# A change to a kernel

A Trainium2 kernel in Tile. Each change is traced through the code before it is run; then its result is given, and at the end why.

## The inputs

From the reference program:

~~~python
D_MODEL = 1024
BATCH = 1
SEQ = 256
DEPTH = 2
GRID_W = 64
CTX_LEN = 256
N_MIXERS = 4
MIX_RET, MIX_NAT, MIX_POOL, MIX_SWA = 0, 1, 2, 3
N_RET = len(range(MIX_RET, DEPTH, N_MIXERS))
N_NAT = len(range(MIX_NAT, DEPTH, N_MIXERS))
N_POOL = len(range(MIX_POOL, DEPTH, N_MIXERS))
N_SWA = len(range(MIX_SWA, DEPTH, N_MIXERS))
EPS = 1e-6
NEG_INF = -1e30
ROPE_BASE = 10000.0
FFN_HIDDEN = 2816
RET_HEADS = 4
RET_QK_DIM = D_MODEL // RET_HEADS
RET_V_DIM = 2 * RET_QK_DIM
RET_CHUNK = 128
NAT_HEADS = 16
NAT_HEAD_DIM = D_MODEL // NAT_HEADS
NAT_KH = 8
NAT_KW = 16
POOL_WINDOWS = (2, 4, 8, 16)
POOL_GROUPS = len(POOL_WINDOWS)
POOL_GROUP_DIM = D_MODEL // POOL_GROUPS
SWA_Q_HEADS = 16
SWA_KV_HEADS = 4
SWA_HEAD_DIM = D_MODEL // SWA_Q_HEADS
SWA_WINDOW = 128
SWA_BLOCK = 128
RMS_EPS = 1e-6
Q_BLOCK = 128
NEG_INF_2 = -1e30
T5_BUCKETS = 32
T5_MAX_EXACT = T5_BUCKETS // 2
T5_MAX_DISTANCE = 1024
DIFF_HEADS = 4
DIFF_HEAD_DIM = 64
MOBA_HEADS = 4
MOBA_HEAD_DIM = 128
def setup_inputs(seed=0):
    out = dict(first_inputs(seed))
    for name, value in second_inputs(seed + 1).items():
        if name != "x":
            out[name + "_2"] = value
    return out
def setup_inputs(seed=0):
    import zlib
    import numpy as np
    out = dict(_drawn_inputs(seed))
    spreads = {}
    factors = {'norm_g': 3.723,
     'ret_gn_g': 8.0,
     'nat_rpb': 8.0,
     'mla_q_norm_2': 5.756,
     'mla_kv_norm_2': 2.858}
    for name, (base, spread) in spreads.items():
        noise = np.random.default_rng([zlib.crc32(name.encode()), seed]).standard_normal(out[name].shape)
        drawn = base * np.exp(spread * noise) if base else spread * noise
        out[name] = jnp.asarray(drawn.astype(out[name].dtype))
    for name, factor in factors.items():
        out[name] = (out[name] * factor).astype(out[name].dtype)
    return out
~~~

## The kernel

This version passes the check below. Parts that the changes do not touch are left out, as marked.

~~~python
import math
from contextlib import ExitStack
from functools import partial
from types import SimpleNamespace
import numpy as np
import concourse.bass as bass
from concourse import mybir
F32 = mybir.dt.float32
F32R = mybir.dt.float32r
BF = mybir.dt.bfloat16
I32 = mybir.dt.int32
AF = mybir.ActivationFunctionType
OP = mybir.AluOpType
AX = mybir.AxisListType
D = 1024
NK = 8
FH = 22
EPS = 1e-6
NEG = -1e30
NSLOT = 71
LAM_INIT = [0.8 - 0.6 * math.exp(-0.3 * l) for l in range(2)]
class _Nop:
    def __getattr__(self, name):
        return self
    def __call__(self, *a, **k):
        return self
    def __getitem__(self, i):
        return self
    def __iter__(self):
        return iter(())
NOP = _Nop()
class _Pinned:
    def __init__(self, tc, engine):
        self.tc, self.engine = tc, engine
    def __getattr__(self, name):
        f = getattr(self.engine, name)
        def g(*a, **k):
            return self.tc.keep_in_program_order(f(*a, **k))
        return g
class Pipe:
    def __init__(self):
        self.units = []
        self.pending = []
        self.spacing = 1
        self.credit = 1.0
    def add(self, stages):
        self.units.append(list(stages))
    def tick(self):
        if self.pending and self.credit >= 1 and self.pending[0][1]():
            self.add(self.pending.pop(0)[0])
            self.credit -= 1
        self.credit = min(self.credit + 1.0 / self.spacing, 1.5)
        for u in self.units:
            f = u.pop(0)
            if f:
                f()
        self.units = [u for u in self.units if u]
        return bool(self.units or self.pending)
class Prog:
    def __init__(self, nc, tc, ctx, io, plan):
        self.io = io
        self.tc = tc
        self.rec = plan is None
        self.plan = [] if plan is None else plan
        if self.rec:
            self.nc = self.pinned = NOP
        else:
            self.nc = nc
            self.pinned = SimpleNamespace(vector=_Pinned(tc, nc.vector), scalar=_Pinned(tc, nc.scalar),
                                          tensor=_Pinned(tc, nc.tensor), gpsimd=nc.gpsimd, sync=nc.sync)
            pool = lambda n, b, **k: ctx.enter_context(tc.tile_pool(name=n, bufs=b, **k))
            self.cpool = pool("const", 1)
            self.spool = pool("slots", 1)
            self.wst = pool("wst", 3)
            self.wsp = pool("wsp", 4)
            self.mst = pool("mst", 2)
            self.junkp = pool("junk", 1)
            self.sm = pool("small", 3)
            self.pp = pool("psum", 8, space=bass.MemoryType.PSUM)
            self.dpool = pool("dram", 1, space=bass.MemoryType.DRAM)
        self.free_slots = list(range(NSLOT))
        self.where = {}
        self.nget = self.ndma = self.nsplit = 0
        self.staged = {}
        self.ready = {}
        self.bg = []
        self.tail256 = False
        self.acc = self.acc_last = None
    def const(self, name, shape, dt=F32):
        if self.rec:
            return NOP
        return self.cpool.tile(shape, dt, name=name)
    def small(self, n, dt=F32):
        if self.rec:
            return NOP
        return self.sm.tile([128, n], dt, name=f"sm{n}")
    def psum(self):
        if self.rec:
            return NOP
        return self.pp.tile([128, 512], F32, name="ps")
    def slot(self, dt=F32):
        if self.rec:
            return NOP
        i = self.free_slots.pop(0)
        t = self.spool.tile([128, 512], dt, name=f"s{i}")
        self.where[id(t)] = (i, t)
        return t
    def rslot(self):
        return self.slot(F32R)
    def free(self, *ts):
        if self.rec:
            return
        for t in ts:
            i, _ = self.where.pop(id(t))
            self.free_slots.append(i)
    STAGE = 3
    SPLIT = 4
    def _dma_to(self, n):
        while self.ndma < min(n, len(self.plan)):
            ap, a, b, _ = self.plan[self.ndma]
            t = self.wst.tile([128, 1024], F32, name="wst")
            v = t[:, :a * b].rearrange("p (a b) -> p a b", a=a)
            self.nc.sync.dma_start(v, ap)
            self.staged[self.ndma] = v
            self.ndma += 1
    def ensure(self, n):
        if self.rec:
            return
        n = min(self.nget + n, len(self.plan))
        while self.nsplit < n:
            i = self.nsplit
            if self.plan[i][3]:
                if i > self.nget:
                    break
                self._dma_to(i + 1)
                self.ready[i] = self.staged.pop(i)
                self.nsplit += 1
                continue
            self._dma_to(i + 1)
            v = self.staged.pop(i)
            a, b = self.plan[i][1:3]
            h = self.wsp.tile([128, 1024], F32R, name="wh")
            l = self.wsp.tile([128, 1024], F32R, name="wl")
            h = h[:, :a * b].rearrange("p (a b) -> p a b", a=a)
            l = l[:, :a * b].rearrange("p (a b) -> p a b", a=a)
            self.nc.scalar.activation(h, v, AF.Copy)
            self.nc.vector.tensor_sub(l, v, h.bitcast(F32))
            self.ready[i] = (h, l)
            self.nsplit += 1
            self._dma_to(self.nsplit + self.STAGE)
    def get(self, ap, a, b, raw=False, ahead=2):
        if self.rec:
            self.plan.append((ap, a, b, raw))
            return (NOP, NOP)
        assert self.plan[self.nget][1:] == (a, b, raw), (self.nget, a, b)
        self.ensure(1 if raw else 1 + ahead)
        r = self.ready.pop(self.nget)
        self.nget += 1
        if self.bg and not raw and ahead:
            self.bg.pop(0)()
        return r
    def drain_bg(self):
        while self.bg:
            self.bg.pop(0)()
    def mm3(self, out, w, x, start, stop):
        mm = self.nc.tensor.matmul
        mm(out, w[0], x[0], start=start, stop=False)
        mm(out, w[0], x[1], start=False, stop=False)
        mm(out, w[1], x[0], start=False, stop=stop)
    def gemm(self, out, w, xs, k0=0, nk=None, first=True, last=True):
        nk = nk or len(xs)
        for i in range(nk):
            self.mm3(out, (w[0][:, i], w[1][:, i]), xs[k0 + i],
                     first and i == 0, last and i == nk - 1)
    def lead(self, src, halves, mm):
        for i, hv in enumerate(halves):
            src.stats(hv)
            src.bcast(hv)
            for k in range(NK):
                src.make(k, hv)
                if i + 1 < len(halves):
                    if k == 3:
                        src.stats(halves[i + 1])
# ... lines 184 to 187 left out
    def group(self, chunks, halves, src):
        accs = [self.psum() for _ in chunks]
        def mm(k, hv):
            _, a, b = hv
            hi, lo = src.x[k]
            for p, w in zip(accs, chunks):
                self.mm3(p[:, a:b], (w[0][:, k], w[1][:, k]), (hi[:, a:b], lo[:, a:b]), k == 0, k == NK - 1)
        self.lead(src, halves, mm)
        return src.x, accs
    def tail(self, halves, steps, src):
        for f in steps(halves[0]):
            f()
        s = steps(halves[1])
        for i, f in enumerate(s):
            f()
            if i == (0 if len(s) == 3 else 1):
                src.stats(halves[0])
            if i == (1 if len(s) == 3 else 2):
                src.bcast(halves[0])
                src.make(0, halves[0])
                src.make(1, halves[0])
    def split(self, hi, lo, src, scale=None):
        nc = self.nc
        if scale is None:
            nc.scalar.activation(hi, src, AF.Copy)
            nc.vector.tensor_sub(lo, src, hi.bitcast(F32))
        else:
            nc.scalar.activation(hi, src, AF.Copy, scale=scale)
            nc.vector.scalar_tensor_tensor(lo, src, scale, hi.bitcast(F32), op0=OP.mult, op1=OP.subtract)
    def st_add(self, src, a, b, last=False):
        nc = self.nc
        if self.acc is None:
            self.acc = self.slot()
            nc.scalar.activation(self.acc[:, a:b], src, AF.Square)
        else:
            sq = self.slot()
            nc.scalar.activation(sq[:, a:b], src, AF.Square)
            if last:
                self.acc_last = sq
            else:
                nc.vector.tensor_add(self.acc[:, a:b], self.acc[:, a:b], sq[:, a:b])
                self.free(sq)
    def pow_rstd(self, out, src, n, inv):
        self.nc.vector.tensor_scalar(out, src, inv, EPS, op0=OP.mult, op1=OP.add)
        self.nc.gpsimd.tensor_tensor(out, out, self.mhalf[:, :n], op=OP.pow)
    def st_rstd(self, a, b, last=True):
        nt = (b - a) // 128
        r = self.small(4)
        def sums(x):
            ps = self.psum()
            for t in range(nt):
                self.nc.tensor.matmul(ps[:, t:t + 1], x[:, a + t * 128:a + (t + 1) * 128], self.ones[:, :1],
                                      start=True, stop=True)
            return ps[:, :nt]
        if self.acc_last is None:
# ... lines 243 to 249 left out
        if last:
            self.free(*[x for x in (self.acc, self.acc_last) if x is not None])
            self.acc = self.acc_last = None
        return r
    def bcast(self, r, nt):
        rb = self.psum()
        for t in range(nt):
            self.nc.tensor.matmul(rb[:, t * 128:(t + 1) * 128], r[:, t:t + 1].to_broadcast([128, 128]),
                                  self.ident, start=True, stop=True)
        return rb
    def ada(self, l, j, halves):
        prog, nc = self, self.nc
        T = halves[-1][2]
        class Src:
            def __init__(self):
                self.x = [None] * NK
                self.r, self.rb, self.done = {}, {}, set()
                self.tiles = []
            def stats(self, hv):
                v, a, b = hv
                if v not in self.r:
                    self.r[v] = prog.st_rstd(a, b, b == T)
            def bcast(self, hv):
                v, a, b = hv
                if v not in self.rb:
                    self.rb[v] = prog.bcast(self.r[v], (b - a) // 128)
            def make(self, k, hv):
                v, a, b = hv
                if (k, v) in self.done:
                    return
                self.done.add((k, v))
                if self.x[k] is None:
                    self.x[k] = prog.rslot(), prog.rslot()
                    self.tiles.extend(self.x[k])
                    self.x[k] = tuple(t[:, :T] for t in self.x[k])
                hi, lo = self.x[k]
                u = prog.slot()
                gs, sh = prog.mp(l, j, 1, k, v), prog.mp(l, j, 0, k, v)
                nc.vector.scalar_tensor_tensor(u[:, a:b], prog.h[k][:, a:b], gs, self.rb[v][:, :b - a],
                                               op0=OP.mult, op1=OP.mult)
                nc.scalar.activation(hi[:, a:b], u[:, a:b], AF.Identity, bias=sh)
                nc.vector.scalar_tensor_tensor(lo[:, a:b], u[:, a:b], sh, hi.bitcast(F32)[:, a:b],
                                               op0=OP.add, op1=OP.subtract)
                prog.free(u)
        return Src()
    def mp(self, l, j, kind, k, v):
        return self.P[l][:, 3 * j + kind, k, v:v + 1]
    def mod_tiles(self, l, group):
        j = group // 3
        nv = 2 if l == 0 or group in (0, 1, 2, 3, 4) else 1
        out = [(l, group, k, nv) for k in range(NK)]
        return out
    def queue_mod(self, groups):
        if self.rec:
            return
        tiles = [x for l, g in groups for x in self.mod_tiles(l, g)]
        state = {"next": 0, "st": {}}
        def dma(n):
            while state["next"] < min(n, len(tiles)):
                l, g, k, nv = tiles[state["next"]]
                t = self.mst.tile([128, 1024], F32, name="mst")
                self.nc.sync.dma_start(t, self.io["wm"][l, g * NK + k])
                state["st"][state["next"]] = t
                state["next"] += 1
        def one(i):
            def f():
                dma(i + 2)
                l, g, k, nv = tiles[i]
                t = state["st"].pop(i)
                for v in range(nv):
                    junk = self.junkp.tile([128, 1024], BF, name="junk")
                    self.pinned.vector.scalar_tensor_tensor(
                        junk, t, 1.0, self.sb[:, v], op0=OP.mult, op1=OP.mult,
                        accum_out=self.P[l][:, g, k, v:v + 1])
                if k == NK - 1:
                    self.mod_params(l, g, nv)
            return f
        self.bg += [one(i) for i in range(len(tiles))]
    def mod_params(self, l, g, nv):
        nc = self.nc
        p = self.P[l][:, g, :, :nv]
        nc.vector.tensor_add(p, p, self.bm[:, l, g, :].unsqueeze(2).to_broadcast([128, NK, nv]))
        j, kind = divmod(g, 3)
        if kind == 1:
            nc.vector.scalar_tensor_tensor(p, p, 1.0, self.ng[:, l, j, :].unsqueeze(2).to_broadcast([128, NK, nv]),
                                           op0=OP.add, op1=OP.mult)
        elif kind == 2 and j != 1:
            nc.vector.tensor_scalar(p, p, 0.5, None, op0=OP.mult)
    def ffn(self, l, f, j, halves, src, nxt, hook=None):
        nc, io = self.nc, self.io
        T = halves[-1][2]
        G = []
# ... lines 342 to 361 left out
        for m in range(2, FH):
# ... lines 363 to 368 left out
            evac(*ab)
            if T == 256 and m in hook:
                hook[m]()
        self.free(*src.tiles)
        parts = ((0, 8), (8, 8), (16, 6))
        for m in range(NK - 1 if T == 512 else NK):
# ... lines 375 to 378 left out
            if m == NK - 1:
                self.ensure(3)
            self.residual(l, j, m, p, halves, True)
            if m == 1 and hook and T == 512:
                hook()
            if m >= 1 and T == 256:
                src = src2 = nxt() if m == 1 else src2
                for k in range(m + 1):
                    src.make(k)
        if T == 512:
# ... lines 389 to 391 left out
            def steps(hv):
                _, a, b = hv
                g = [(t[0][:, a:b], t[1][:, a:b]) for t in G]
                def step(w, k0, n):
                    def fn():
                        self.gemm(p[:, a:b], w, g, k0, n, k0 == 0, k0 == 16)
                        if k0 == 16:
                            self.residual(l, j, m, p, [hv], True)
                    return fn
                return [step(w, k0, n) for w, (k0, n) in zip(ws, parts)]
            src = nxt()
            self.tail(halves, steps, src)
            self.ensure(1)
        if T == 512:
            self.free(*[t for g in G for t in g])
# ... lines 407 to 409 left out
    def residual(self, l, j, m, p, halves, stats):
        for v, a, b in halves:
            self.nc.vector.scalar_tensor_tensor(self.h[m][:, a:b], p[:, a:b], self.mp(l, j, 2, m, v),
                                                self.h[m][:, a:b], op0=OP.mult, op1=OP.add)
        if stats:
            a, b = halves[0][1], halves[-1][2]
            self.st_add(self.h[m][:, a:b], a, b, m == NK - 1 and b - a == 256 and self.tail256)
    def ret_tables(self):
        nc, io = self.pinned, self.io
        d, z, s, t = (self.small(8) for _ in range(4)) if not self.rec else (NOP,) * 4
        lg = self.const("lg", [128, 8])
        w = [self.const(f"lgw{i}", [128, 8]) for i in range(5)]
# ... lines 422 to 443 left out
        for h in range(4):
            f, b = slice(h, h + 1), slice(4 + h, 5 + h)
            row = []
            for jt in range(2):
                x = dif[:, jt * 256:jt * 256 + 256]
# ... lines 449 to 455 left out
                self.free(u)
                row.append(tab)
            tabs.append(row)
        self.free(dif)
        self.tabs = tabs
    def ret(self, l, j, src, nxt):
        nc, io = self.nc, self.io
        HV = [(0, 0, 256), (1, 256, 512)]
# ... lines 464 to 469 left out
        H = [dict() for _ in range(4)]
# ... lines 471 to 488 left out
        def qk(h):
# ... lines 490 to 493 left out
            else:
                ps = []
                for i in range(2):
# ... lines 497 to 500 left out
                    if i == 0:
                        H[h]["q"] = rope(ps[0], ps[1], 1.0)
            if "q" not in H[h]:
                H[h]["q"] = rope(ps[0], ps[1], 1.0)
            H[h]["k"] = rope(ps[2], ps[3], 1.0 / 16)
        def tokmajor(i, h):
            ps = [self.psum() for _ in range(4)]
            for c in range(4):
                w = self.get(io["rvg"][i, h, :, 2 * c:2 * c + 2], 2, 512)
                for n in range(2):
                    k = 2 * c + n
                    for t in range(4):
                        x = xs[k] if not self.rec else (NOP, NOP)
                        ts = slice(t * 128, t * 128 + 128)
                        self.mm3(ps[t], (x[0][:, ts], x[1][:, ts]), (w[0][:, n], w[1][:, n]), k == 0, k == NK - 1)
            return ps
        def v(h):
            H[h]["v"] = []
            for p in tokmajor(0, h):
                hi, lo = self.rslot(), self.rslot()
                self.split(hi, lo, p)
                H[h]["v"].append((hi, lo))
        def g(h):
            H[h]["g"] = []
            for p in tokmajor(1, h):
                t = self.slot()
                nc.scalar.activation(t, p, AF.Silu)
                H[h]["g"].append(t)
        def scores(h):
            H[h]["a"] = []
            for jt in range(4):
# ... lines 532 to 534 left out
                for d in range(2):
                    kk, qq = H[h]["k"][d], H[h]["q"][d]
                    self.mm3(p[:, :n], (kk[0][:, js], kk[1][:, js]), (qq[0][:, :n], qq[1][:, :n]), d == 0, d == 1)
                tab = tabs[h][jt % 2] if not self.rec else NOP
                s, hi, lo = self.slot(), self.rslot(), self.rslot()
                nc.vector.tensor_mul(s[:, :n], p[:, :n], tab[:, 256:] if jt < 2 else tab)
# ... lines 541 to 545 left out
        def o(h):
# ... lines 547 to 550 left out
            for it in range(4):
                p = self.psum()
                jts = range(4) if it < 2 else (2, 3)
                for n, jt in enumerate(jts):
                    A, V = H[h]["a"][jt], H[h]["v"][jt]
# ... lines 556 to 569 left out
        def tr(h):
            H[h]["yT"] = []
            for d in range(4):
                p = self.psum()
                for it in range(4):
                    nc.tensor.transpose(p[:, it * 128:it * 128 + 128], H[h]["y"][it][:, d * 128:d * 128 + 128],
                                        self.ident)
                hi, lo = self.rslot(), self.rslot()
                self.split(hi, lo, p, gn[:, 4 * h + d:4 * h + d + 1])
                H[h]["yT"].append((hi, lo))
            self.free(*H[h]["y"])
        nsrc = []
        def out(h):
            def part(w, m, hv, stats):
                a, b = hv[0][1], hv[-1][2]
                n = m % 2
                p = self.psum()
                self.gemm(p[:, a:b], (w[0][:, 4 * n:4 * n + 4], w[1][:, 4 * n:4 * n + 4]),
                          [(t[0][:, a:b], t[1][:, a:b]) for t in H[h]["yT"]])
                self.residual(l, j, m, p, hv, stats)
# ... lines 590 to 617 left out
    def nat(self, l, j, src, nxt):
        nc, io = self.nc, self.io
        LC = [(0, 0, 256), (1, 256, 512)]
# ... lines 621 to 624 left out
        V = [[] for _ in range(4)]
        def vout(n, ps):
            for t in range(4):
                hi, lo = self.rslot(), self.rslot()
                self.split(hi, lo, ps[t])
                V[t].append((hi, lo))
        def vmm(ps, t, k, w, i):
            ts = slice(t * 128, t * 128 + 128)
            self.mm3(ps[t], (xs[k][0][:, ts], xs[k][1][:, ts]), (w[0][:, i], w[1][:, i]), k == 0, k == NK - 1)
        ps = [self.psum() for _ in range(4)]
        ws = [self.get(io["nv"][0, :, 2 * c:2 * c + 2], 2, 512, ahead=0) for c in range(4)]
        def mm(k, hv):
            for t in (0, 1) if hv[0] == 0 else (2, 3):
                vmm(ps, t, k, ws[k // 2], k % 2)
# ... lines 639 to 649 left out
        def proj_k(p):
            w = self.get(io["nqk"][1, p], NK, 128)
            a = self.psum()
            self.gemm(a, w, xs)
            hi, lo = self.rslot(), self.rslot()
            self.split(hi, lo, a)
            Kt[p] = (hi, lo)
        def proj_q(p):
            w = self.get(io["nqk"][0, p], NK, 128)
            a = self.psum()
            self.gemm(a[:, :256], w, [(x[0][:, :256], x[1][:, :256]) for x in xs])
            Q[p] = [self.rslot(), self.rslot()]
            for i, t in enumerate(Q[p]):
                r, z = slice(64 * i, 64 * i + 64), slice(64 - 64 * i, 128 - 64 * i)
                nc.gpsimd.memset(t.bitcast(F32)[z], 0.0)
                self.split(t[r, :256], t[r, 256:], a[r, :256], 0.125)
# ... lines 666 to 735 left out
        def wo(k):
            for a, w in zip(acc, ws):
                self.mm3(a[:, :256], (w[0][:, k], w[1][:, k]), (O[k][:, :256], O[k][:, 256:]), k == 0, k == NK - 1)
# ... lines 739 to 752 left out
        L = [(0, 0, 256)]
# ... lines 754 to 764 left out
    def prep2(self):
# ... lines 766 to 774 left out
        rv = self.dpool.tile([8, 384], F32, name="rv") if not self.rec else NOP
# ... lines 776 to 803 left out
        MAGIC = 12582912.0
# ... lines 805 to 845 left out
    def prep2_bias(self):
        nc = self.pinned
        anti, rows = self.bias_rows
        self.bias = []
        for i, u in enumerate(rows):
            t, ps = self.slot(), self.psum()
            nc.tensor.matmul(ps, anti[:, :128], u, start=True, stop=True)
            nc.vector.tensor_copy(t, ps)
            self.free(u)
            self.bias += [t[:, :256], t[:, 256:]]
        self.free(anti)
        self.bias += [self.tri[:, :256]] * 8 if not self.rec else [NOP] * 8
    def pair(self):
        t = self.rslot()
        self.pairs.append(t)
        return t[:, :256], t[:, 256:]
# ... lines 862 to 868 left out
            def stats(self, hv):
                pass
            bcast = stats
            def make(self, k, hv):
                hsrc(k)
                g = prog.n2[:, l, n, k:k + 1]
                hi, lo = self.x[k] = prog.pair()
                h = prog.h[k][:, :256]
                nc.scalar.activation(hi, h, AF.Copy, scale=g)
                nc.vector.scalar_tensor_tensor(lo, h, g, hi.bitcast(F32), op0=OP.mult, op1=OP.subtract)
                prog.st_add(h, 0, 256)
            def rstd(self):
                return prog.st_rstd(0, 256)
            def settle(self):
                pass
# ... lines 884 to 890 left out
            def stats(self, hv):
                pass
# ... lines 893 to 922 left out
            def settle(self):
                rb = prog.bcast(self.r1, 2)
                for k in range(NK):
                    h = prog.h[k][:, :256]
                    nc.vector.scalar_tensor_tensor(h, h, prog.fg[:, k:k + 1], rb[:, :256], op0=OP.mult, op1=OP.mult)
        return Src()
    def rms_rows(self, r):
        rb = self.bcast(r, 2)
        t = self.slot()
        self.nc.scalar.activation(t[:, :256], rb[:, :256], AF.Copy)
        return t
    def post(self, l, n, Y):
        nc = self.nc
        r = self.st_rstd(0, 256)
        rb = self.bcast(r, 2)
        def src(k):
            y = Y[k // 2][:, 256 * (k % 2):256 * (k % 2) + 256] if not self.rec else NOP
            nc.vector.scalar_tensor_tensor(y, y, self.n2[:, l, n, k:k + 1], rb[:, :256], op0=OP.mult, op1=OP.mult)
            nc.vector.tensor_add(self.h[k][:, :256], self.h[k][:, :256], y)
            if k == NK - 1:
                self.free(*Y)
        return src
    def block2(self, l, src):
# ... lines 946 to 951 left out
        QK = {}
        def fm(m):
            w = self.get(io["w2"][l, m], NK, 128)
            p = self.psum()
            self.gemm(p[:, :256], w, xs)
            return p
        def scaled(p, s):
            nc.vector.tensor_mul(s[:, :256], p[:, :256], rb[:, :256])
        def qk(name, m):
            qk_out(name, fm(m))
# ... lines 962 to 1049 left out
        def mla_k():
            w = self.get(io["ukn"][l], 8, 128)
            x, e = QK["ckv"], QK["kpe"]
            for h in range(8):
                p = self.psum()
                self.mm3(p[:, :256], (w[0][:, h], w[1][:, h]), (x[:, :256], x[:, 256:]), True, False)
                nc.tensor.matmul(p[:, :256], self.mx, e[:, :256], start=False, stop=False)
                nc.tensor.matmul(p[:, :256], self.mx, e[:, 256:], start=False, stop=True)
                t = self.rslot()
                self.split(t[:, :256], t[:, 256:], p[:, :256])
                QK[f"mk{h}"] = t
# ... lines 1061 to 1073 left out
        BR = {}
# ... lines 1075 to 1088 left out
        def transposed(s):
            p = self.psum()
            tr = nc.tensor.transpose
            tr(p[:, 0:128], s[:, 0:128], self.ident)
            tr(p[:, 128:256], s[:, 128:256], self.ident)
            tr(p[:, 384:512], s[:, 256:384], self.ident)
            hi, lo = self.rslot(), self.rslot()
            for a, b in ((0, 256), (384, 512)):
                self.split(hi[:, a:b], lo[:, a:b], p[:, a:b])
            for t in (hi, lo):
                nc.gpsimd.memset(t.bitcast(F32)[:, 256:384], 0.0)
            return hi, lo
        def scores(q, k):
            p = self.psum()
            for qt in range(2):
                a = qt * 128
                self.mm3(p[:, qt * 256:qt * 256 + 256], (q[:, a:a + 128], q[:, 256 + a:384 + a]),
                         (k[:, :256], k[:, 256:]), True, True)
            return p
        def pv(out, v, c, t):
            for kt in range(2):
                vv = v[kt] if not self.rec else (NOP, NOP)
                q = slice(256 * kt, 256 * kt + 256)
                self.mm3(out, (vv[0][:, c], vv[1][:, c]), (t[0][:, q], t[1][:, q]), kt == 0, kt == 1)
        def diff(h):
            u = {}
            def S():
# ... lines 1116 to 1120 left out
                (s1, m1), (s2, m2) = o
                if self.rec:
                    q = []
                nc.vector.tensor_scalar(m2[:, 6:8], m2[:, 4:6], self.neglam[:, l:l + 1], None, op0=OP.mult)
# ... lines 1125 to 1130 left out
            def T():
                u["t"] = transposed(u["s"])
                self.free(u["s"])
            def V():
                p = self.psum()
                pv(p[:, :256], QK["dv"], slice(h * 128, h * 128 + 128), u["t"])
                self.free(*u["t"])
                o, sq = self.slot(), self.slot()
                nc.scalar.activation(o[:, :256], p[:, :256], AF.Copy)
                nc.scalar.activation(sq[:, :256], p[:, :256], AF.Square)
                u["o"], u["sq"] = o, sq
            def N():
                p = self.psum()
                for t in range(2):
                    nc.tensor.matmul(p[:, t:t + 1], u["sq"][:, 128 * t:128 * t + 128], self.ones[:, :1],
                                     start=True, stop=True)
                u["r"] = self.small(4)
                self.pow_rstd(u["r"][:, :2], p[:, :2], 2, 1.0 / 128)
                self.free(u["sq"])
            def B():
                p = self.bcast(u["r"], 2)
                o = u["o"]
                nc.vector.scalar_tensor_tensor(o[:, :256], o[:, :256], self.sv[:, l, 0:1], p[:, :256],
                                               op0=OP.mult, op1=OP.mult)
                t = self.rslot()
                self.split(t[:, :256], t[:, 256:], o[:, :256])
                self.free(o)
                BR[0, h] = t
            return [S, None, T, None, V, None, N, None, B]
        def norm_p(s, sm):
            for i, (a, b) in enumerate(((0, 128), (128, 384))):
                nc.vector.tensor_scalar(s[:, a:b], s[:, a:b], sm[:, 4 + i:5 + i], None, op0=OP.mult)
        def moba(h):
            u = {}
            def S():
                q, k = QK[f"bq{h}"], QK[f"bk{h}"]
                p = scores(q, k)
                s, sm = softmax(p, self.bias[4 + h], 128 ** -0.5, 1.0)
                norm_p(s, sm)
                self.free(q, k)
                u["s"] = s
            def T():
                u["t"] = transposed(u["s"])
                self.free(u["s"])
            def V():
                p = self.psum()
                pv(p[:, :256], QK["bv"], slice(h * 128, h * 128 + 128), u["t"])
                self.free(*u["t"])
                t = self.rslot()
                self.split(t[:, :256], t[:, 256:], p[:, :256])
                BR[1, h] = t
# ... lines 1182 to 1185 left out
            def S():
                q, k = QK[f"mq{h}"], QK[f"mk{h}"]
                p = scores(q, k)
                s, sm = softmax(p, self.bias[8 + h], 1.0, 96 ** -0.5)
                norm_p(s, sm)
                self.free(q, k)
                u["s"] = s
            def T():
                u["t"] = transposed(u["s"])
                self.free(u["s"])
            def V():
                i, pr = h % 2, h // 2
                if i == 0:
                    hold[pr] = self.psum()
                pv(hold[pr][:, 256 * i:256 * i + 256], QK["mv"], slice(pr * 128, pr * 128 + 128), u["t"])
                self.free(*u["t"])
                if i:
                    t = self.rslot()
                    for n in range(2):
                        rr = slice(64 * n, 64 * n + 64)
                        self.split(t[rr, :256], t[rr, 256:], hold[pr][rr, 256 * n:256 * n + 256])
                    BR[2, pr] = t
            return [S, None, T, None, V]
        GT = []
        def gate(i):
            p = fm(20 + i)
            s = self.slot() if i % 2 == 0 else GT[-1]
            if i % 2 == 0:
                GT.append(s)
            o = s[:, 256 * (i % 2):256 * (i % 2) + 256] if not self.rec else NOP
            nc.vector.tensor_mul(o, p[:, :256], rb[:, :256])
            nc.scalar.activation(o, o, AF.Tanh, scale=0.5)
        pipe = Pipe()
        def do(f, *args):
            f(*args)
            pipe.tick()
# ... lines 1222 to 1229 left out
        units += [(mla, h, "mv", f"mk{h}") for h in range(8)] + [(moba, h, "bv", f"bk{h}") for h in range(4)]
        pipe.pending = [(f(h), (lambda a=a, b=b: a in QK and b in QK)) for f, h, a, b in units]
        pipe.spacing = 2.5
        tok("dv", 0, pipe.tick)
# ... lines 1234 to 1249 left out
        M = []
        for mp in range(4):
# ... lines 1252 to 1259 left out
            for b in range(3):
                g = GT[b * 4 + mp] if not self.rec else NOP
                nc.vector.scalar_tensor_tensor(g, g, 1.0, ps[b], op0=OP.add, op1=OP.mult)
            g = [GT[b * 4 + mp] if not self.rec else NOP for b in range(3)]
            nc.vector.tensor_add(g[0], g[0], g[1])
            nc.vector.tensor_add(g[0], g[0], g[2])
# ... lines 1266 to 1272 left out
        Y = self.outs(io["wo2"][l], [(0, 8)], M)
        self.free(*[x for mp in range(4) for x in QK[f"m{mp}"]])
        return self.xplain(l, 2, self.post(l, 1, Y))
    def outs(self, W, parts, X):
        nc = self.nc
        Y = []
        for m in range(NK):
            p = self.psum()
            for i, (k0, n) in enumerate(parts):
                w = self.get(W[m, :, k0:k0 + n], n, 128)
                self.gemm(p[:, :256], w, X, k0, n, i == 0, i == len(parts) - 1)
            if m == NK - 1:
                self.ensure(3)
            if m % 2 == 0:
                Y.append(self.slot())
            y = Y[-1][:, 256 * (m % 2):256 * (m % 2) + 256]
            nc.scalar.activation(y, p[:, :256], AF.Copy)
            self.st_add(p[:, :256], 0, 256, m == NK - 1)
        return Y
    def mlp2(self, l, src):
# ... lines 1293 to 1298 left out
        def evac(p):
            v, t = self.slot(), self.rslot()
            nc.vector.scalar_tensor_tensor(v[:, :256], p[:, :256], 0.0, rb[:, :256], op0=OP.max, op1=OP.mult)
            nc.scalar.activation(t[:, :256], v[:, :256], AF.Square)
            nc.gpsimd.tensor_mul(v[:, 256:], v[:, :256], v[:, :256])
            nc.vector.tensor_sub(t[:, 256:], v[:, 256:], t.bitcast(F32)[:, :256])
            self.free(v)
            ut.append(t)
            U.append((t[:, :256], t[:, 256:]))
# ... lines 1308 to 1317 left out
        Y = self.outs(io["wdn"][l], [(k, 8) for k in (0, 8, 16, 24)], U)
        self.free(*ut)
        return self.xplain(l + 1, 0, self.post(l, 3, Y))
    def start(self):
        nc, io = self.nc, self.io
        c = self.const
        cr = [self.slot() for _ in range(4)]
        for i in range(4):
            nc.sync.dma_start(cr[i][:1, :], io["cb"][:, i // 2, 512 * (i % 2):512 * (i % 2) + 512])
        sp = c("sp", [128, NK, 2])
        nc.sync.dma_start(sp, io["cp"])
        self.ident = c("ident", [128, 128])
        self.ones = c("ones", [128, 2])
        self.mhalf = c("mhalf", [128, 8])
        nc.vector.memset(self.ones, 1.0)
        nc.vector.memset(self.mhalf, -0.5)
        self.h = [self.slot() for _ in range(NK)]
        for k in range(NK):
            nc.sync.dma_start(self.h[k], io["hx"][:, k])
        nc.scalar.activation(sp, sp, AF.Silu)
        self.sb = c("sb", [128, 2, 1024])
        for v in range(2):
            for i in range(2):
                ps = self.psum()
                nc.tensor.matmul(ps, self.ones[:1, :1].to_broadcast([1, 128]), cr[2 * v + i][:1, :],
                                 start=True, stop=True)
                nc.scalar.activation(self.sb[:, v, 512 * i:512 * i + 512], ps, AF.Silu)
        self.free(*cr)
        self.P = [c(f"P{l}", [128, 9, NK, 2]) for l in range(2)]
        self.queue_mod([(0, 1)])
        row = [self.slot(), self.slot()]
        for n in range(2):
            ps = self.psum()
            for q in range(4):
                w = self.get(io["wms"][n, :, 2 * q:2 * q + 2], 2, 512, raw=True)
                for i in range(2):
                    k = 2 * q + i
                    nc.tensor.matmul(ps[:2, :], sp[:, k], w[:, i], start=k == 0, stop=k == NK - 1) \
                        if not self.rec else None
                if n or q:
                    if self.bg:
                        self.bg.pop(0)()
                if n == 0 and q == 1:
                    nc.gpsimd.dma_start(self.ident, io["ident"])
                    self.ng = c("ng", [128, 2, 3, NK])
                    nc.gpsimd.dma_start(self.ng, io["ng"])
                    self.bm = c("bm", [128, 2, 9, NK])
                    nc.gpsimd.dma_start(self.bm, io["bm"])
            nc.scalar.activation(row[n][:2, :], ps[:2, :], AF.Copy)
        if not self.rec:
            self._dma_to(9)
        self.drain_bg()
        for k in range(NK):
            self.st_add(self.h[k], 0, 512)
        pt = self.psum()
        for k in range(NK):
            nc.tensor.matmul(pt[:, 2 * k:2 * k + 2], row[k // 4][:2, (k % 4) * 128:(k % 4 + 1) * 128],
                             self.ident[:2, :2], start=True, stop=True)
        nc.vector.tensor_copy(self.P[0][:, 0].rearrange("p a b -> p (a b)"), pt[:, :16])
        self.mod_params(0, 0, 2)
        self.free(*row)
    def run(self, stop=None):
        nc, io = self.nc, self.io
        LC = [(0, 0, 256), (1, 256, 512)]
        L = [(0, 0, 256)]
        self.start()
        self.queue_mod([(0, g) for g in (2, 3, 4, 5, 6, 7, 8)])
        ada = lambda l, j, hv: (lambda: self.ada(l, j, hv))
        src = ada(0, 0, LC)()
        src = self.ffn(0, 0, 0, LC, src, ada(0, 1, LC), self.ret_tables)
        if stop == "ffn0":
            return self.dump()
        self.drain_bg()
        self.queue_mod([(1, g) for g in (0, 1, 2, 3, 4, 5, 6, 7, 8)])
        src = self.ret(0, 1, src, ada(0, 2, LC))
        if stop == "ret":
            return self.dump()
        src = self.ffn(0, 1, 2, LC, src, ada(1, 0, LC))
        if stop == "ffn1":
            return self.dump()
        src = self.ffn(1, 0, 0, LC, src, ada(1, 1, LC))
        if stop == "ffn2":
            return self.dump()
        self.drain_bg()
        self.tail256 = True
        src = self.nat(1, 1, src, ada(1, 2, L))
        if stop == "nat":
            return self.dump()
        src = self.ffn(1, 1, 2, L, src, self.first_src, {4: self.prep2, 16: self.prep2_bias})
        if stop == "ffn3":
            return self.dump()
        nl = 1 if stop == "s0" else 2
        for l in range(nl):
            src = self.mlp2(l, self.block2(l, src))
        for k in range(NK):
            src.h(k)
            nc.sync.dma_start(io["out"][:, k], self.h[k][:, :256])
    def dump(self):
        self.drain_bg()
        if not self.rec:
            for k in range(NK):
                self.nc.sync.dma_start(self.io["out"][:, k], self.h[k])
def layout(inputs):
    f = lambda a: np.ascontiguousarray(a)
    g = {k: np.asarray(v) for k, v in inputs.items()}
    o = {}
    h = np.concatenate([g["x"][0], g["ctx"][0]], 0)
    o["hx"] = f(h.T.reshape(NK, 128, 512).transpose(1, 0, 2))
    c2 = np.stack([g["c"][0], g["c_ctx"]])
    o["cb"] = f(c2[None])
    o["cp"] = f(c2.reshape(2, NK, 128).transpose(2, 1, 0))
    o["anti"] = np.ascontiguousarray(np.eye(128, dtype=np.float32)[::-1])
    o["ident"] = np.eye(128, dtype=np.float32)
    o["ng"] = f(g["norm_g"].reshape(2, 3, NK, 128).transpose(3, 0, 1, 2))
    o["bm"] = f(g["b_mod"].reshape(2, 9, NK, 128).transpose(3, 0, 1, 2))
    wm = g["w_mod"]
    o["wms"] = f(wm[0][:, :1024].reshape(NK, 128, 2, 512).transpose(2, 1, 0, 3))
    o["wm"] = f(wm.transpose(0, 2, 1).reshape(2, 72, 128, 1024))
    col = lambda w, nk: w.reshape(w.shape[:-2] + (nk, 128, w.shape[-1] // 128, 128))
    tiles = lambda w, nk: f(np.moveaxis(col(w, nk), (-4, -3, -2, -1), (-2, -3, -4, -1)))
    o["win"] = tiles(g["ffn_w_in"], NK)
    o["wout"] = tiles(g["ffn_w_out"], FH)
    w = tiles(g["ret_w_in"][0][:, :2048], NK)
    o["rqk"] = w.reshape(2, 8, 128, NK, 128)
    w = g["ret_w_in"][0][:, 2048:].reshape(NK, 128, 2, 4, 512)
    o["rvg"] = f(w.transpose(2, 3, 1, 0, 4))
    w = g["ret_w_out"][0].reshape(4, 4, 128, 4, 2, 128)
    o["rwo"] = f(w.transpose(0, 3, 2, 4, 1, 5).reshape(4, 4, 128, 8, 128))
    o["gn"] = f(g["ret_gn_g"][0].reshape(16, 128).T)
    o["dec"] = f(np.concatenate([g["ret_decay_f"][0], g["ret_decay_b"][0]])[None])
    i = np.arange(256, dtype=np.float32)
    o["dif"] = f((i[None, :] - i[:, None]).reshape(2, 128, 256).transpose(1, 0, 2))
    inv = np.float32(10000.0) ** (-np.arange(0, 256, 2, dtype=np.float32) / np.float32(256))
    ang = (inv[:, None] * i[None, :]).astype(np.float32).astype(np.float64)
    o["rope"] = f(np.stack([np.cos(ang), np.sin(ang)], 1).astype(np.float32))
    w = g["nat_w_qkv"][0]
    o["nqk"] = tiles(w[:, :2048], NK).reshape(2, 8, 128, NK, 128)
    o["nv"] = f(w[:, 2048:].reshape(NK, 128, 2, 512).transpose(2, 1, 0, 3))
    o["nwo"] = tiles(g["nat_w_o"][0], NK)
    c0 = np.clip(np.arange(64) - 8, 0, 48)
    cc = np.arange(64)
# ... lines 1459 to 1463 left out
    b = np.where(inw[None, None, :, None, :], b, np.float32(0))
    o["rpb"] = f(b.reshape(16, 128, 384))
    o["natmask"] = f(np.concatenate([m, m], 0))
    o["relb"] = g["rel_bias_2"]
# ... lines 1468 to 1475 left out
    o["tri"] = f(np.where(k > 128 + q, NEG, 0.0).astype(np.float32))
    o["pos"] = f(g["positions_2"]).astype(np.int32, copy=False).reshape(1, 256)
    iv = (10000.0 ** (-np.arange(16, dtype=np.float32) * np.float32(2.0) / np.float32(32))).astype(np.float32)
    rc = np.zeros((128, 4), np.float32)
    rc[64:, 0] = np.tile(iv, 4)
# ... lines 1481 to 1484 left out
    o["ropecol"] = rc
    o["lam"] = f(g["diff_lambda_2"].reshape(1, 512))
    cv = lambda a: a.reshape(2, NK, 128).transpose(2, 0, 1)
    o["n2"] = f(np.stack([cv(g[n + "_2"]) for n in
                          ("norm_mix_pre", "norm_mix_post", "norm_mlp_pre", "norm_mlp_post")], 2))
    o["fg"] = f(g["final_norm_g"].reshape(NK, 128).T)
    o["sv"] = f(np.concatenate([g["diff_subln_2"][None], g["mla_q_norm_2"].reshape(2, 2, 128).transpose(1, 0, 2),
                                g["mla_kv_norm_2"][None]], 0).transpose(2, 1, 0))
    m = np.arange(128)
# ... lines 1494 to 1498 left out
    fm = np.concatenate([w[..., 3072:3456], kt, w[..., 0:1024], w[..., 1536:2560], w[..., 3488:]], -1)
    o["w2"] = tiles(fm, NK)
    v = np.stack([w[..., 1024:1536], w[..., 2560:3072]], 1)
    o["w2v"] = f(v.reshape(2, 2, NK, 128, 512).transpose(0, 1, 3, 2, 4))
    uq = g["mla_w_uq_2"].reshape(2, 256, 8, 96)
    uq = np.concatenate([uq, uq[..., 80:96], uq[..., 64:80]], -1)
    o["uq"] = f(uq.reshape(2, 2, 128, 8, 128).transpose(0, 2, 3, 1, 4).reshape(2, 128, 16, 128))
    kv = g["mla_w_ukv_2"].reshape(2, 128, 8, 128)
    o["ukn"] = f(np.concatenate([kv[..., :64], np.zeros_like(kv[..., 64:])], -1))
    o["ukv"] = f(kv[..., 64:].reshape(2, 128, 1, 512))
    w = g["w_branch_2"].reshape(2, 3, 4, 128, 4, 2, 128)
    o["wbr"] = f(w.transpose(0, 1, 4, 3, 5, 2, 6).reshape(2, 3, 4, 128, 8, 128))
    o["wo2"] = tiles(g["w_out_2"], NK)
    o["wup"] = tiles(g["w_up_2"], NK)
    o["wdn"] = tiles(g["w_down_2"], 32)
    return o
def build(nc, tc, ctx, io, stop=None):
    p = Prog(nc, tc, ctx, io, None)
    p.run(stop)
    q = Prog(nc, tc, ctx, io, p.plan)
    q.run(stop)
def kernel(**inputs):
# ... lines 1521 to 1525 left out
    for name, a in layout(inputs).items():
        arrays["in_" + name] = a
        io[name] = nc.dram_tensor("in_" + name, a.shape, mybir.dt.from_np(a.dtype), kind="ExternalInput").ap()
    io["out"] = nc.dram_tensor("out_0", (128, NK, 256), F32, kind="ExternalOutput").ap()
# ... lines 1530 to 1532 left out
    got = np.asarray(r.results[0]["out_0"])
    return np.ascontiguousarray(got.transpose(2, 1, 0).reshape(1, 256, 1024))
~~~

## The check

Each version is built for the chip and then run in the instruction-level simulator with its race detector on. The run must end, and the outputs must be finite and agree with the reference within bounds. A version can fail by a data race, a semaphore race, a deadlock, NaN or inf, wrong values, a read of memory that it has not written, or a refusal by the build. The simulator fills memory that was never written with NaN and refuses most reads of bytes that still belong to an earlier tile. Tile gives a tile its slot at its first write; tiles of one tag take their slots in the order in which the code first writes them, while other ready work may be reordered; a deadlock over slots is found when the kernel is built. The race detector takes semaphore waits and drains, with what follows from them, as order. Queue order serves between TensorE's matmuls and transposes, except in the row-tile case below; on another engine it does not order a compute instruction's write after an earlier compute instruction's read, whatever the distance. It also counts as data races, when nothing orders them, two engines on one PSUM bank and 32-partition quadrant, reads included; two matmuls from different row tiles of one tiling mode into one bank and quadrant; and two Pool instructions in which different Q7 cores both read or both write the same 16 partitions, the cores being counted from each operand's start partition. A wait on an engine's compute instruction covers its earlier compute instructions. Most reads of SBUF or PSUM bytes last written under another tensor's name are refused, padding included.

## Change 1, to the kernel above

~~~diff
--- before.py
+++ after.py
@@ -85,6 +85,7 @@
         self.ready = {}
         self.bg = []
         self.tail256 = False
+        self.pool_lo = (14, 15)
         self.acc = self.acc_last = None
     def const(self, name, shape, dt=F32):
         if self.rec:
@@ -144,7 +145,7 @@
             h = h[:, :a * b].rearrange("p (a b) -> p a b", a=a)
             l = l[:, :a * b].rearrange("p (a b) -> p a b", a=a)
             self.nc.scalar.activation(h, v, AF.Copy)
-            self.nc.vector.tensor_sub(l, v, h.bitcast(F32))
+            (self.nc.gpsimd if i in self.pool_lo else self.nc.vector).tensor_sub(l, v, h.bitcast(F32))
             self.ready[i] = (h, l)
             self.nsplit += 1
             self._dma_to(self.nsplit + self.STAGE)
@@ -299,10 +300,10 @@
         nv = 2 if l == 0 or group in (0, 1, 2, 3, 4) else 1
         out = [(l, group, k, nv) for k in range(NK)]
         return out
-    def queue_mod(self, groups):
+    def queue_mod(self, groups, skip=0):
         if self.rec:
             return
-        tiles = [x for l, g in groups for x in self.mod_tiles(l, g)]
+        tiles = [x for l, g in groups for x in self.mod_tiles(l, g)][skip:]
         state = {"next": 0, "st": {}}
         def dma(n):
             while state["next"] < min(n, len(tiles)):
@@ -1344,9 +1345,10 @@
                 nc.scalar.activation(self.sb[:, v, 512 * i:512 * i + 512], ps, AF.Silu)
         self.free(*cr)
         self.P = [c(f"P{l}", [128, 9, NK, 2]) for l in range(2)]
-        self.queue_mod([(0, 1)])
-        row = [self.slot(), self.slot()]
-        for n in range(2):
+        self.queue_mod([(0, 1)], 4)
+        row = [self.slot() for _ in range(3)]
+        pt = self.psum()
+        for n in range(3):
             ps = self.psum()
             for q in range(4):
                 w = self.get(io["wms"][n, :, 2 * q:2 * q + 2], 2, 512, raw=True)
@@ -1354,27 +1356,26 @@
                     k = 2 * q + i
                     nc.tensor.matmul(ps[:2, :], sp[:, k], w[:, i], start=k == 0, stop=k == NK - 1) \
                         if not self.rec else None
-                if n or q:
-                    if self.bg:
-                        self.bg.pop(0)()
+                if (4 * n + q) % 3 == 2 and len(self.bg) > 1:
+                    self.bg.pop(0)()
                 if n == 0 and q == 1:
                     nc.gpsimd.dma_start(self.ident, io["ident"])
                     self.ng = c("ng", [128, 2, 3, NK])
                     nc.gpsimd.dma_start(self.ng, io["ng"])
                     self.bm = c("bm", [128, 2, 9, NK])
                     nc.gpsimd.dma_start(self.bm, io["bm"])
+                if n == 1 and q == 0:
+                    for k in range(NK):
+                        self.st_add(self.h[k], 0, 512)
             nc.scalar.activation(row[n][:2, :], ps[:2, :], AF.Copy)
-        if not self.rec:
-            self._dma_to(9)
+            for k in range(4):
+                o = 8 * n + 2 * k
+                nc.tensor.matmul(pt[:, o:o + 2], row[n][:2, k * 128:(k + 1) * 128], self.ident[:2, :2],
+                                 start=True, stop=True)
+        nc.vector.tensor_copy(self.P[0][:, 0].rearrange("p a b -> p (a b)"), pt[:, :16])
+        nc.vector.tensor_copy(self.P[0][:, 1, :4].rearrange("p a b -> p (a b)"), pt[:, 16:24])
+        self.mod_params(0, 0, 2)
         self.drain_bg()
-        for k in range(NK):
-            self.st_add(self.h[k], 0, 512)
-        pt = self.psum()
-        for k in range(NK):
-            nc.tensor.matmul(pt[:, 2 * k:2 * k + 2], row[k // 4][:2, (k % 4) * 128:(k % 4 + 1) * 128],
-                             self.ident[:2, :2], start=True, stop=True)
-        nc.vector.tensor_copy(self.P[0][:, 0].rearrange("p a b -> p (a b)"), pt[:, :16])
-        self.mod_params(0, 0, 2)
         self.free(*row)
     def run(self, stop=None):
         nc, io = self.nc, self.io
@@ -1431,7 +1432,7 @@
     o["ng"] = f(g["norm_g"].reshape(2, 3, NK, 128).transpose(3, 0, 1, 2))
     o["bm"] = f(g["b_mod"].reshape(2, 9, NK, 128).transpose(3, 0, 1, 2))
     wm = g["w_mod"]
-    o["wms"] = f(wm[0][:, :1024].reshape(NK, 128, 2, 512).transpose(2, 1, 0, 3))
+    o["wms"] = f(wm[0][:, :1536].reshape(NK, 128, 3, 512).transpose(2, 1, 0, 3))
     o["wm"] = f(wm.transpose(0, 2, 1).reshape(2, 72, 128, 1024))
     col = lambda w, nk: w.reshape(w.shape[:-2] + (nk, 128, w.shape[-1] // 128, 128))
     tiles = lambda w, nk: f(np.moveaxis(col(w, nk), (-4, -3, -2, -1), (-2, -3, -4, -1)))
~~~

### Trace

1. The diff, hunk by hunk.
 - `self.pool_lo = (14, 15)`: two plan indices.
 - `ensure`: for those indices the low-part subtraction moves from VectorE to GpSimd. It touches one `wst` tile, one `wh` and one `wl`.
 - `queue_mod(groups, skip=0)`: drops the first `skip` tiles of the list. Tags `mst` and `junk`.
 - `start`: `queue_mod([(0, 1)], 4)`; three `row` slots; `pt` requested before the loop; three passes instead of two; new pop condition; `st_add` over h moved to n=1, q=0; four transposing matmuls per pass; a second copy into `P[0][:, 1, :4]`; `_dma_to(9)` gone; `drain_bg` moved after the copies.
 - `layout`: `wms` grows from 2 to 3 blocks of 512 columns.

2. Does the new `wms` block hold what the new copy claims? `wm[0][:, :1536].reshape(NK, 128, 3, 512).transpose(2, 1, 0, 3)` gives [3,128,8,512]. Block n holds columns 512n..512n+511. Block 2 is columns 1024..1535. In `wm`, tile `g * NK + k` covers columns 128(8g+k) onward, so group 1 with k=0 starts at 1024. Block 2 is therefore group 1, k=0..3, exactly the four tiles that `[skip:]` drops. The array is declared from `a.shape`, so `io["wms"][2, ...]` is in bounds.

3. Transposing matmuls. `o = 8 * n + 2 * k`: n=0 writes columns 0..7, n=1 writes 8..15, n=2 writes 16..23. Each takes `row[n][:2, k*128:(k+1)*128]` as stationary with K=2, M=128, and `self.ident[:2, :2]` as moving with N=2, so column o+v holds row v. `P` is [128,9,8,2]; `P[0][:, 0]` flattens to 16 columns ordered (k, v), matching 0..15. `P[0][:, 1, :4]` is 4 by 2 with steps 2 and 1, merging to 8 contiguous columns, matching 16..23.

4. Could `start=True` on twelve matmuls in one bank destroy earlier columns? The Trainium skill's PSUM page states that such a matmul clears written bits over the bank and quadrants, not the data. Each column is written once and nothing accumulates in `pt`, so a cleared bit costs nothing. The accumulating group in `ps` is another live PSUM tile, hence another bank. The `pt` writes of pass n come between the groups of `ps` n and n+1 in code order, and reordering them would not disturb either bank. VectorE reads `pt` only after its writers, by Tile's dependency.

5. Is `ident` loaded before its first reader? The load is written at n=0, q=1; the first matmul on it comes after q=3 of n=0. Writer precedes reader in the code, and Tile puts a wait between the DMA and TensorE. `row[n][:2, :]` is written by the activation directly before; only partitions 0..1 are read. `ps[:2, :]` is fully written by the eight matmuls with M=2, N=512.

6. Slots of the PSUM tag. `pt` is requested before `ps` of pass 0, but its first write follows that pass. First-write order is ps0, pt, ps1, ps2, after the four `sb` tiles. That makes eight tiles in eight slots, even if none were released. `st_add` takes no PSUM. No cycle can arise here.

7. Background pops. After the skip the list holds k=4,5,6,7. The condition `(4 * n + q) % 3 == 2 and len(self.bg) > 1` is met by index at 2, 5, 8 and 11. At 2 the length goes 4 to 3, at 5 to 2, at 8 to 1. At 11 the length is 1, so nothing pops. `get` with raw=True pops nothing, by `not raw`. The k=7 closure therefore runs in `drain_bg`, after both copies.

8. Does `mod_params(0, 1, 2)` see a full group? It is called inside the k=7 closure. By then P[0][:,1,0..3] were written by the copy and 4..6 by the pops, with 7 written just before the call. It reads `bm` and `ng`, created and loaded at n=0, q=1. `mod_params(0, 0, 2)` follows the first copy. Every element gets its bias once.

9. `mst` trips: i=0 calls `dma(2)` and fills two buffers; i=1 calls for a third, which needs tile 0's release, its readers being already emitted; i=2 takes the fourth; i=3 asks for 5 and the `min` with 4 stops it. `junk` has one buffer, reused by successive VectorE instructions under Tile's waits.

10. `st_add` at n=1, q=0. The loads of `h` are written earlier in `start`. `acc` is None there, k=0 creates it, and k=1..7 square and add. Nothing else calls `st_add` before the `ada` statistics. Slots: cr took s0..s3 and went to the tail; h has s4..s11; row s12..s14; acc s15; sq s16 to s22, each returned. That is far below 71. All three rows are returned at the end, so the later peak is unchanged. The rotation differs, but every printed `free` follows the last printed use of its tile.

11. The recording pass: `bg` is empty and `queue_mod` returns, `row` holds NOPs, `pt` is NOP, and `P`, `bm` and `ident` accept every index. `get` records 12 raw entries where there were 8. The building pass makes the same 12 calls, so the assertion on (a, b, raw) holds.

12. `_dma_to(9)` removed: is something staged only there? The first unsplit entry is now 12, and `ensure(1 + ahead)` calls `self._dma_to(i + 1)` before `self.staged.pop(i)`. Raw entries 0..11 go through the same call. Staging then runs to i+4 entries, three outstanding tiles in three `wst` buffers, as each split's reads are already written. It was a prefetch only.

13. GpSimd subtraction for indices 14 and 15, which are non-raw since raw ends at 11. Operands: `v` in `wst`, `h` and `l` in `wsp`, all SBUF, 128 partitions from 0. The GpSimd rule against PSUM is not touched. Is two-input elementwise work legal there? The Trainium skill's GPSIMD page measures `tensor_tensor` on that engine, with ordinary elementwise arithmetic in fp32. Output dtype is F32R; the skill does not state a bar on it, nor does it confirm rounding there. The printed GpSimd writes use F32 views, so this is the least witnessed operand. A low part in either rounding keeps the value close.

14. Ordering around that subtraction. `h` comes from ScalarE, so GpSimd gets a cross-engine wait; the matmuls on `l` wait on GpSimd; the next DMA into that `wst` buffer waits for both readers; index 18 reuses the `wl` buffer after the matmuls. All are tile accesses that Tile tracks. For Q7 cores, every operand starts at partition 0, so core k meets only its own 16 partitions, in this instruction and in the `pow` on full tiles.

15. Left-out lines (`ffn`, `lead`, `st_rstd`, `unit`) are not printed; nothing visible in them is shown to depend on absolute plan indices. `kernel` is partly left out as well.

16. Weighing. No fault followed from any step. The riskiest new accesses are the F32R output of the GpSimd subtraction, and the group-1 parameters assembled from two sources; the latter closes on `len(self.bg) > 1`, which holds the k=7 closure until `drain_bg`. The forecast is a pass, with the remaining doubt on a builder rule for that GpSimd output.

Verdict before the run: it passes the check (chance of passing: 85 in 100).

### Result

The version passed the check.

## Why change 1 passed

A near version read memory that it had not written, or went out of bounds:

~~~text
RuntimeError: Attempt to read data for sbuf tensor P0_126 (id: 23) accessed memory that's partially uninitialized
~~~

From that version to this one:

~~~diff
--- before.py
+++ after.py
@@ -1357,5 +1357,5 @@
                     nc.tensor.matmul(ps[:2, :], sp[:, k], w[:, i], start=k == 0, stop=k == NK - 1) \
                         if not self.rec else None
-                if (4 * n + q) % 3 == 2 and self.bg:
+                if (4 * n + q) % 3 == 2 and len(self.bg) > 1:
                     self.bg.pop(0)()
                 if n == 0 and q == 1:
@@ -1373,5 +1373,4 @@
                 nc.tensor.matmul(pt[:, o:o + 2], row[n][:2, k * 128:(k + 1) * 128], self.ident[:2, :2],
                                  start=True, stop=True)
-        self.ensure(4)
         nc.vector.tensor_copy(self.P[0][:, 0].rearrange("p a b -> p (a b)"), pt[:, :16])
         nc.vector.tensor_copy(self.P[0][:, 1, :4].rearrange("p a b -> p (a b)"), pt[:, 16:24])
~~~

Nothing faulty runs. Group 1's parameters now have two writers: the copy from `pt[:, 16:24]` fills k=0..3 and the background closures fill k=4..7. The k=7 closure calls `mod_params(0, 1, 2)`, whose first `tensor_add(p, p, ...)` reads `P[0][:, 1, :, :2]`, all eight k.

Rule, from the code and the message: every byte of that operand must be written before that instruction in the code, since a dependency can only reach back to writes already issued.

Four closures are queued, and `(4 * n + q) % 3 == 2` holds at indices 2, 5, 8 and 11. With `len(self.bg) > 1` the lengths go 4, 3, 2, 1, and index 11 pops nothing. The k=7 closure waits for `self.drain_bg()`, after both copies.

The near version tested only `self.bg`. Index 11 (n=2, q=3) popped the k=7 closure inside the loop, before the copy into `self.P[0][:, 1, :4]`. Its `mod_params` read k=0..3 unwritten while k=4..7 were filled: "partially uninitialized" on `P0_126`, the tensor named `P0`. The message does not name the reading instruction; `tensor_add` is the likely one.

Before the change all eight k came from closures in order, so the last one always saw a full group.

The trace in hindsight. The forecast was right. Steps 7 and 8 decided it: the pop count leaves the k=7 closure to `drain_bg`, and the copy then precedes `mod_params`. Recounted: columns 1024..1535, twelve matmuls into `pt`, eight PSUM tiles, squares in s16 to s22, twelve raw entries, and index 18 on the `wl` buffer of index 14. Step 15 rested on left-out lines. The pass settles step 13's doubt, the F32R output of the GpSimd subtraction, for build and simulator; a chip was not run.

To carry over. When part of a parameter group gets a new writer while queued closures finish the group, count the pops by hand and check that the closure that reads the whole group is issued after the new write.
